# A change to a kernel

A Trainium2 kernel in raw Bass. Each change is traced through the code before it is run; then its result is given, and at the end why.

## The inputs

From the reference program:

~~~python
D_MODEL = 1024
BATCH = 1
SEQ = 512
DEPTH = 1
HEAD_DIM = 64
ROPE_THETA = 10000.0
RMS_EPS = 1e-6
NEG_BIG = -1e30
SWA_HEADS = 8
SWA_KV_HEADS = 2
SWA_WINDOW = 128
SWA_BLOCK = 128
NSA_HEADS = 8
NSA_KV_HEADS = 2
CMP_LEN = 32
CMP_STRIDE = 16
CMP_HIDDEN = 256
SEL_BLOCK = 64
SEL_TOPN = 16
SEL_QCHUNK = 64
NSA_WINDOW = 512
NSA_BLOCK = 128
NSA_N_GATES = 3
KV_W = HEAD_DIM * SWA_KV_HEADS
NKV_W = HEAD_DIM * NSA_KV_HEADS
SPLIT_SIZES = (
    SWA_HEADS * HEAD_DIM, KV_W, KV_W,
    NSA_HEADS * HEAD_DIM,
    NKV_W, NKV_W, NKV_W, NKV_W, NKV_W, NKV_W,
    NSA_HEADS * NSA_N_GATES,
)
IN_WIDTH = sum(SPLIT_SIZES)
MIX_WIDTH = (SWA_HEADS + NSA_HEADS) * HEAD_DIM
PEER_HEADS = 8
N_KEYS = 128
N_EXPERTS = N_KEYS * N_KEYS
PEER_QDIM = 256
PEER_TOPK = 16
PEER_CHUNK = 128
kernel_name = "hymba_swa_sink_nsa_peer_block"
_drawn_inputs = setup_inputs
def setup_inputs(seed: int = 0) -> dict:
    key = jax.random.key(seed)
    ks = jax.random.split(key, 20)
    f32 = jnp.float32
    nrm = lambda k, shape, scale: jax.random.normal(k, shape, f32) * scale
    L = DEPTH
    return {
        "x": nrm(ks[0], (BATCH, SEQ, D_MODEL), 1.0),
        "positions": jnp.broadcast_to(jnp.arange(SEQ, dtype=jnp.int32)[None, :], (BATCH, SEQ)),
        "norm_attn": 1.0 + nrm(ks[1], (L, D_MODEL), 0.02),
        "w_in": nrm(ks[2], (L, D_MODEL, IN_WIDTH), D_MODEL ** -0.5),
        "attn_sinks": nrm(ks[3], (L, SWA_HEADS), 0.5),
        "cmp_k_pos": nrm(ks[4], (L, CMP_LEN, HEAD_DIM), 0.1),
        "cmp_k_w1": nrm(ks[5], (L, CMP_LEN * HEAD_DIM, CMP_HIDDEN), (CMP_LEN * HEAD_DIM) ** -0.5),
        "cmp_k_w2": nrm(ks[6], (L, CMP_HIDDEN, HEAD_DIM), CMP_HIDDEN ** -0.5),
        "cmp_v_pos": nrm(ks[7], (L, CMP_LEN, HEAD_DIM), 0.1),
        "cmp_v_w1": nrm(ks[8], (L, CMP_LEN * HEAD_DIM, CMP_HIDDEN), (CMP_LEN * HEAD_DIM) ** -0.5),
        "cmp_v_w2": nrm(ks[9], (L, CMP_HIDDEN, HEAD_DIM), CMP_HIDDEN ** -0.5),
        "w_out": nrm(ks[10], (L, MIX_WIDTH, D_MODEL), MIX_WIDTH ** -0.5),
        "norm_ffn": 1.0 + nrm(ks[11], (L, D_MODEL), 0.02),
        "peer_w_query": nrm(ks[12], (L, D_MODEL, PEER_HEADS * PEER_QDIM), D_MODEL ** -0.5),
        "peer_sub_keys_1": nrm(ks[13], (L, N_KEYS, PEER_QDIM // 2), (PEER_QDIM // 2) ** -0.5),
        "peer_sub_keys_2": nrm(ks[14], (L, N_KEYS, PEER_QDIM // 2), (PEER_QDIM // 2) ** -0.5),
        "peer_expert_down": nrm(ks[15], (L, N_EXPERTS, D_MODEL), D_MODEL ** -0.5),
        "peer_expert_up": nrm(ks[16], (L, N_EXPERTS, D_MODEL), 0.5),
        "norm_f": 1.0 + nrm(ks[17], (D_MODEL,), 0.02),
    }
def setup_inputs(seed=0):
    import zlib
    import numpy as np
    out = dict(_drawn_inputs(seed))
    spreads = {}
    factors = {'norm_attn': 2.812,
     'attn_sinks': 18.427,
     'cmp_k_pos': 4.063,
     'norm_f': 8.254,
     'cmp_v_pos': 3.284,
     'norm_ffn': 3.609}
    for name, (base, spread) in spreads.items():
        noise = np.random.default_rng([zlib.crc32(name.encode()), seed]).standard_normal(out[name].shape)
        drawn = base * np.exp(spread * noise) if base else spread * noise
        out[name] = __import__('jax').numpy.asarray(drawn.astype(out[name].dtype))
    for name, factor in factors.items():
        out[name] = (out[name] * factor).astype(out[name].dtype)
    return out
~~~

## The kernel

This version passes the check below. Parts that the changes do not touch are left out, as marked.

~~~python
import concourse.bass as bass
from concourse import mybir
from concourse.alu_op_type import AluOpType as ALU
import numpy as np
F32, F32R, BF16, F16 = mybir.dt.float32, mybir.dt.float32r, mybir.dt.bfloat16, mybir.dt.float16
U32, I32 = mybir.dt.uint32, mybir.dt.int32
ACT = mybir.ActivationFunctionType
X_AXIS = mybir.AxisListType.X
P = 128
T, D = 512, 1024
KC, TB = D // P, T // P
DH, HALF = 64, 32
HEADS, GROUPS = 8, 2
HPG = HEADS // GROUPS
COLS = 512
N_GATES = 3 * HEADS
CMP_LEN, CMP_STRIDE, CMP_HIDDEN = 32, 16, 256
NC = (T - CMP_LEN) // CMP_STRIDE + 1
LP = CMP_LEN // 2
CP = NC + 1
PH, NK, TOPK = 8, 128, 16
NEG = -1e30
EPS = 1e-6
TILES_IN, TILES_OUT, TILES_Q = 4, 2, 4
TILES = TILES_IN + TILES_OUT + TILES_Q
TD = 384
TDB = TD // P
GB = 4
NGB = NK // GB
TG = 32
NTG = TD // TG
TL = 2
PSTEP = 4
E_REST = 2 * PH
E_SLOTS = 30
E_DVE = E_SLOTS + 2
E_GATES = E_SLOTS + 4
def early_to(i):
    return E_GATES + (3 * i + 1) // 2
E_LAST = early_to(NTG)
NE = E_LAST + 4
E_UP = early_to(NTG - 3)
GSCALE = 2.0 ** 15
POOL_KEYS = {4: 0, 6: 1, 9: 2, 11: 3, 14: 4, 18: 5, 23: 6, 28: 7}
DR = 4
DH_R = 3
UH = 3
E_TOK = 3
GR = 8
PICKS = PH * TOPK
def pick_order():
    order = [("D", p) for p in range(2 * TOPK)]
    for h in range(PH):
        order += [("U", h * TOPK + k) for k in range(TOPK)]
        if h + 2 < PH:
            order += [("D", (h + 2) * TOPK + k) for k in range(TOPK)]
    return order
ORDER = pick_order()
LAST_D = [max(n for n, u in enumerate(ORDER) if u == ("D", h * TOPK + TOPK - 1)) for h in range(PH)]
def units_by(e):
    if e < NE:
        return max(0, e - 3) * 3 // 5
    last = NK - 4
    start = (NE - 4) * 3 // 5
    return min(len(ORDER), start + -(-(e - NE + 1) * (len(ORDER) - start) // (last - NE)))
TWO_PI = 2.0 * np.pi
PI_A = 6.28125
PI_B = float(np.float32(np.round((TWO_PI - PI_A) * 2.0 ** 19) / 2.0 ** 19))
PI_C = float(np.float32(TWO_PI - PI_A - PI_B))
ROUND = 1.5 * 2.0 ** 23
PI_CLAMP = float(np.nextafter(np.float32(np.pi), np.float32(0)))
SWA, SEL, WIN = range(3)
UNITS = [(qb, br, h) for qb in range(TB) for br in (SWA, SEL, WIN) for h in range(HEADS)]
K_OF = {SWA: 0, SEL: 2, WIN: 3}
STEP_QB = 3 * HEADS
def width(qb, br):
    return min(qb + 1, 2) * P if br == SWA else (qb + 1) * P
def tile_used(i):
    if i < TILES_IN:
        return "pj_done", TB * (i + 1)
    if i < TILES_IN + TILES_OUT:
        return "wo_ps", TB * (i - TILES_IN + 1)
    return "q_ps", 4 * (i - TILES_IN - TILES_OUT + 1)
def f32(ap):
    return ap.bitcast(F32)
def build(nc, x, pos, params, consts, consts_b, consts_h, wts, wgate, w1, w2, subkeys, norms, down, rows, up, y):
    at = [16512]
    def size(shape, dt):
        return int(np.prod(shape[1:])) * (2 if dt in (BF16, F16) else 4)
    def place(name, shape, dt, offset):
        return nc.alloc_sbuf_tensor_at(name, shape, dt, offset=offset)
    def sb(name, shape, dt=F32):
        t = place(name, shape, dt, at[0])
        at[0] += (size(shape, dt) + 31) // 32 * 32
        return t
    xt = sb("xt", [P, TB, D])
    h_hi = sb("h_hi", [P, KC, T], F32R)
    h_lo = sb("h_lo", [P, KC, T], F32R)
    cst = sb("cst", [P, 432])
    ident = cst[:, 0:P]
# ... lines 101 to 107 left out
    g_attn, g_ffn, sinks = prm[:, 0:8], prm[:, 8:16], prm[:, 16:24]
# ... lines 109 to 111 left out
    ssq = sb("ssq", [P, TB])
    ms = sb("ms", [P, TB])
    rt = sb("rt", [P, TB])
    ssq_h = sb("ssq_h", [P, TB, 2])
    rstd = sb("rstd", [P, TB])
    nt = sb("nt", [P, TB])
    base = at[0]
    w_raw = [sb(f"w_raw{i}", [P, KC, COLS]) for i in range(2)]
    w_lo = [place(f"w_lo{i}", [P, KC, COLS], F32R, base + i * 16384) for i in range(2)]
    w_hi = [sb(f"w_hi{i}", [P, KC, COLS], F32R) for i in range(2)]
    q_g1 = place("q_g1", [P, 2, HPG, T], F32, base + 16384)
    after_w = at[0]
    xs = sb("xs", [P, TB, D])
# ... lines 125 to 180 left out
    sk = sb("sk", [P, 2, NK])
# ... lines 182 to 184 left out
    tif = [[sb(f"tif{r}{s}", [P, TB, TOPK]) for s in range(2)] for r in range(2)]
    posn = sb("posn", [P, TB, TOPK], U32)
    pab = [[sb(f"pab{r}{s}", [P, TB, TOPK], U32) for s in range(2)] for r in range(2)]
    hit = [hit_0, [sb(f"hit1{s}", [P, TB, TOPK, TOPK]) for s in range(2)]]
# ... lines 189 to 210 left out
    h_row = sb("h_row", [P, D])
# ... lines 212 to 218 left out
    def up_tile(i):
        u_lo.append(place(f"u_lo{i}", [P, D], F32R, at[0]))
        u_raw.append(sb(f"u_raw{i}", [P, D]))
# ... lines 222 to 242 left out
    junk = place("junk", [P, D], F32, after_w + 16384)
    gates_dram = nc.dram_tensor("gates_dram", (P, NTG, NGB, GB * TG), F32, kind="Internal").ap()
    act_dram = nc.dram_tensor("act_dram", (NE, P, TD), F32, kind="Internal").ap()
    bank = [nc.alloc_psum_tensor(f"bank{i}", [P, 512], F32) for i in range(8)]
    sems = {}
    def S(name):
        if name not in sems:
            sems[name] = nc.alloc_semaphore(name)
        return sems[name]
    x_v = x.rearrange("(b p) d -> b p d", p=P)
    y_v = y.rearrange("(b p) d -> b p d", p=P)
    with nc.Block() as block:
        @block.sync
        def _(sp):
            for b in range(TB):
                sp.dma_start(xt[:, b], x_v[b]).then_inc(S(f"x_loaded{b}"), 16)
                if b == 0:
                    sp.dma_start(cst[:], consts).then_inc(S("cst_loaded"), 16)
# ... lines 261 to 263 left out
            sp.dma_start(wg_raw[:], wgate.rearrange("p (k c) -> p k c", k=KC)).then_inc(S("wg_loaded"), 16)
            def load_down(e):
                if e >= DR:
                    sp.wait_ge(S("pd_done"), e - DR + 1)
                sp.dma_start(d_raw[e % DR][:], down[e].rearrange("p (k e) -> p k e", k=KC))\
                  .then_inc(S(f"d_loaded{e % DR}"), 16)
            for i in range(TILES_IN + TILES_OUT + 2):
                if i >= 2:
                    used, count = tile_used(i - 2)
                    sp.wait_ge(S(used), count)
                if i == TILES_IN + 1:
                    sp.wait_ge(S("s_done"), len(UNITS))
                w_i = wts[i].rearrange("p (k c) -> p k c", k=KC)
                if i == 0:
                    sp.dma_start(w_raw[0][:, 0:KC // 2], w_i[:, 0:KC // 2]).then_inc(S("w0_loaded"), 16)
                    sp.dma_start(w_raw[0][:, KC // 2:], w_i[:, KC // 2:]).then_inc(S("w_loaded0"), 16)
                else:
                    sp.dma_start(w_raw[i % 2][:], w_i).then_inc(S(f"w_loaded{i % 2}"), 16)
                if i == TILES_IN + TILES_OUT:
                    sp.wait_ge(S("mixed_done"), 1)
                    sp.dma_start(sk[:], subkeys.rearrange("p (s k) -> p s k", s=2)).then_inc(S("sk_loaded"), 16)
                    sp.dma_start(h_row[:], norms[1:2].partition_broadcast(P).rearrange("p o d -> p (o d)"))\
                      .then_inc(S("hg_loaded"), 16)
            def load_up(e):
                if e >= DR:
                    sp.wait_ge(S("pu_done"), e - DR + 1)
                sp.dma_start(u_raw[e % DR][:], up[e]).then_inc(S(f"u_loaded{e % DR}"), 16)
            def load_act(e):
                sp.wait_ge(S(f"f_stored{e % 2}"), 16 * (e // 2 + 1))
                if e >= 4:
                    sp.wait_ge(S("w_done"), e - 3)
                sp.dma_start(a_e[e % 4][:], act_dram[e]).then_inc(S(f"a_loaded{e % 4}"), 16)
            def load_gates(n):
                if n == 0:
                    for r in range(2):
                        sp.wait_ge(S(f"ev_stored{r}"), 16 * (NTG // 2))
                if n >= 3:
                    sp.wait_ge(S("w_mul"), (n - 2) * GB)
                sp.dma_start(g_e[n % 3][:].rearrange("p i k t -> p i (k t)"), gates_dram[:, :, n])\
                  .then_inc(S(f"g_loaded{n % 3}"), 16)
            for f in range(NE):
                if f == 0:
                    sp.wait_ge(S("mixed_done"), 1)
                load_down(f)
                if f in (6, 10):
                    i = TILES - 2 + (f == 10)
                    used, count = tile_used(i - 2)
                    sp.wait_ge(S(used), count)
                    sp.dma_start(w_raw[i % 2][:], wts[i].rearrange("p (k c) -> p k c", k=KC))\
                      .then_inc(S(f"w_loaded{i % 2}"), 16)
                if f == E_REST + 4:
                    sp.wait_ge(S("q_ps"), 2 * PH)
                    sp.dma_start(iota_k[:], consts_h.rearrange("p (k t) -> p k t", t=TL))\
                      .then_inc(S("iota_loaded"), 16)
# ... lines 318 to 352 left out
        def _(pool):
            pool.dma_start(w2_sb[:], w2.rearrange("p (k h d) -> p k h d", k=2, h=2)).then_inc(S("w2_loaded"), 16)
            pool.wait_ge(S("w_hi_done"), 1)
            pool.dma_start(w1_sb[1][:], w1[1].rearrange("p (l h) -> p l h", l=LP)).then_inc(S("w1v_loaded"), 16)
            pool.wait_ge(S("hT_ps"), KC)
# ... lines 358 to 364 left out
            def early_low(f):
                pool.wait_ge(S("d_hi_done"), f + 1)
                nc.gpsimd.tensor_tensor(d_lo[f % DR][:], d_raw[f % DR][:], f32(d_hi[f % DH_R][:]), ALU.subtract)\
                    .then_inc(S("f_lo_done"), 1)
            def chosen_keys(hd, s):
                r = hd % 2
                pool.wait_ge(S("hit_eq"), 2 * hd + s + 1)
                nc.gpsimd.tensor_tensor(
                    hit[r][s][:], hit[r][s][:],
                    tif[r][s][:].unsqueeze(2).broadcast_to([P, TB, TOPK, TOPK]), ALU.mult)\
                    .then_inc(S("hit_done"), 1)
            def w_low(i, part):
                k = slice(part * 3, min(part * 3 + 3, KC))
                if i < 8:
                    pool.wait_ge(S("w_hi_done"), i + 1)
                else:
                    pool.wait_ge(S("w_part_hi"), (i - 8) * 3 + part + 1)
                ins = nc.gpsimd.tensor_tensor(w_lo[i % 2][:, k], w_raw[i % 2][:, k], f32(w_hi[i % 2][:, k]),
                                              ALU.subtract)
                ins.then_inc(S("w_part_lo"), 1)
            for part in range(3):
                w_low(6, part)
            for f in range(E_DVE):
                early_low(f)
                if f // 4 < 3 and f % 4 > 0:
                    w_low(7 + f // 4, f % 4 - 1)
                if f in POOL_KEYS:
                    chosen_keys(POOL_KEYS[f], 0)
                if f - 1 in POOL_KEYS:
# ... lines 394 to 404 left out
        def _(act):
            def split_w(i):
                act.wait_ge(S(f"w_loaded{i % 2}"), 16 * (i // 2 + 1))
                if i >= 2:
                    used, count = tile_used(i - 2)
                    act.wait_ge(S(used), count)
                nc.scalar.activation(w_hi[i % 2][:], w_raw[i % 2][:], ACT.Copy).then_inc(S("w_hi_done"), 1)
            def split_w_part(i, part):
                k = slice(part * 3, min(part * 3 + 3, KC))
                if part == 0:
                    act.wait_ge(S(f"w_loaded{i % 2}"), 16 * (i // 2 + 1))
                    used, count = tile_used(i - 2)
                    act.wait_ge(S(used), count)
                nc.scalar.activation(w_hi[i % 2][:, k], w_raw[i % 2][:, k], ACT.Copy).then_inc(S("w_part_hi"), 1)
            def root(b, i):
                act.wait_ge(S("ms_done"), i + 1)
                nc.scalar.activation(rt[:, b:b + 1], ms[:, b:b + 1], ACT.Sqrt).then_inc(S("root_done"), 1)
            def rms(n):
                for b in range(TB):
                    i = n * TB + b
                    if n == 0:
                        act.wait_ge(S(f"x_loaded{b}"), 16)
                    else:
                        act.wait_ge(S("x1_done"), TB + b + 1)
                    if i:
                        act.wait_ge(S("ssq_done"), i)
                    nc.scalar.activation(junk[:], xt[:, b], ACT.Square, accum_out=ssq[:, b:b + 1])\
                      .then_inc(S("ssq_done"), 1)
                    root(b, i)
                    if n == 1 and b == 1:
                        split_w(6)
            def evac_hi(rep, gain):
                for k in range(KC):
                    if rep == 0 and k == KC // 2:
                        act.wait_ge(S("w_loaded0"), 16)
                        nc.scalar.activation(w_hi[0][:, k:], w_raw[0][:, k:], ACT.Copy).then_inc(S("w_hi_done"), 1)
                    act.wait_ge(S("hT_ps"), rep * KC + k + 1)
                    nc.scalar.activation(h_hi[:, k], bank[k][:], ACT.Copy,
                                         **({} if gain is None else {"scale": gain[:, k:k + 1]}))\
                      .then_inc(S("h_hi_done"), 1)
            act.wait_ge(S("one_set"), 1)
            nc.scalar.activation(rt[:, 0:1], nt[:, 0:1], ACT.Sqrt)
            rms(0)
            act.wait_ge(S("wg_loaded"), 16)
            nc.scalar.activation(wg_hi[:], wg_raw[:], ACT.Copy).then_inc(S("wg_hi_done"), 1)
            act.wait_ge(S("w0_loaded"), 16)
            nc.scalar.activation(w_hi[0][:, 0:KC // 2], w_raw[0][:, 0:KC // 2], ACT.Copy).then_inc(S("w0_hi_done"), 1)
            act.wait_ge(S("const_loaded"), 48)
            evac_hi(0, g_attn)
            split_w(1)
            act.wait_ge(S("angles"), 2)
            for i, (dst, src) in enumerate(((sin2, red), (cos2, red2))):
                for half in range(2):
                    nc.scalar.activation(dst[:, :, half], src[:], ACT.Sin,
                                         scale=-1.0 if i == 0 and half == 0 else 1.0).then_inc(S("tables"), 1)
            def evac_T(u):
                n, b = divmod(u, TB)
                act.wait_ge(S("tT_done"), u + 1)
                src = bank[4 + u % 2][:].rearrange("p (j t) -> p j t", j=4)
                if n < 2:
                    nc.scalar.activation(qT[:, n, :, b * P:(b + 1) * P], src, ACT.Copy, scale=DH ** -0.5)\
                      .then_inc(S("evT"), 1)
                else:
                    nc.scalar.activation(kT[:, :, b * P:(b + 1) * P], src, ACT.Copy).then_inc(S("evT"), 1)
            for u in range(16):
                if u >= 1 and u <= 12:
                    evac_T(u - 1)
                if u >= 12:
                    act.wait_ge(S("pj_done"), u + 1)
                    nc.scalar.activation(vnat[:, u - 12], bank[u % 4][:], ACT.Copy).then_inc(S("v_done"), 1)
                if u == 5:
                    split_w(2)
# ... lines 477 to 490 left out
            for g in range(GROUPS):
                rows = slice(DH * g, DH * g + DH)
                nc.scalar.activation(kcT[rows, g, 0:NC], bank[4][rows, 0:NC], ACT.Copy).then_inc(S("kc_done"), 1)
            for s in range(len(UNITS) + 12):
                qb, in_qb = divmod(s, STEP_QB)
                if s < len(UNITS):
# ... lines 497 to 507 left out
                    if in_qb == 15:
                        act.wait_ge(S("c_T"), qb + 1)
                        nc.scalar.activation(c_pT[:], bank[7][:, 256:512].rearrange("p (g t) -> p g t", g=2),
                                             ACT.Copy).then_inc(S("c_pT_done"), 1)
                if 2 <= s < len(UNITS) + 2 and s % 2 == 0:
                    u = s - 2
                    n = width(*UNITS[u][:2])
                    act.wait_ge(S("pT_ps"), u + 1)
                    if u >= 3:
                        act.wait_ge(S("pv_done"), u - 2)
                        act.wait_ge(S("pt_done1"), (u - 3) // 2 + 1)
                    nc.scalar.activation(pt[u % 3][:, 0:n], bank[3][:, 0:n], ACT.Copy).then_inc(S("pt_done0"), 1)
                if in_qb == HEADS + 1 and qb < TB:
                    act.wait_ge(S("es_in_done"), qb + 1)
                    nc.scalar.activation(es[:, qb], es_in[:, qb], ACT.Exp).then_inc(S("es_done"), 1)
            evac_hi(1, None)
            split_w(5)
            nc.scalar.activation(rt[:, 0:1], ms[:, 0:1], ACT.Sqrt)
            rms(1)
            evac_hi(2, g_ffn)
            def d_high(e):
                act.wait_ge(S(f"d_loaded{e % DR}"), 16 * (e // DR + 1))
                if e >= DH_R:
                    act.wait_ge(S("pd_done"), e - DH_R + 1)
                nc.scalar.activation(d_hi[e % DH_R][:], d_raw[e % DR][:], ACT.Copy).then_inc(S("d_hi_done"), 1)
            def early_gelu(f):
                r = f % 2
                act.wait_ge(S("pd_done"), f + 1)
                if f >= 2:
                    act.wait_ge(S(f"f_stored{r}"), 16 * (f // 2))
                nc.scalar.activation(f_act[r][:], bank[6 + r][:, 0:TD], ACT.Gelu).then_inc(S("gelu_done"), 1)
                act.wait_ge(S("gelu_done"), f + 1)
                act.dma_start(act_dram[f], f_act[r][:]).then_inc(S(f"f_stored{r}"), 16)
            def early_step(f):
                if f >= 1:
                    early_gelu(f - 1)
                if f + 2 < NE:
                    d_high(f + 2)
            d_high(0)
            d_high(1)
            for v in range(2 * PH):
                early_step(v)
                act.wait_ge(S("q_ps"), v + 1)
                if v >= 2:
                    act.wait_ge(S("s_ps"), v - 1)
                nc.scalar.activation(q_sb[v % 2][:], bank[v % 2][:], ACT.Copy).then_inc(S("q_done"), 1)
                if v == 0:
                    split_w(7)
# ... lines 556 to 564 left out
            def evac_gates(i, q):
                r = i % 2
                n = i * (TG // PSTEP) + q
                act.wait_ge(S("gate_mm"), n + 1)
                if q == 0 and i >= 2:
                    act.wait_ge(S(f"ev_stored{r}"), 16 * (i // 2))
                src = bank[2 + q % 4][:].rearrange("p (t c) -> p c t", t=PSTEP)
                dst = ev[r][:, :, :, q * PSTEP:(q + 1) * PSTEP].rearrange("p b k t -> p (b k) t")
                nc.scalar.activation(dst, src, ACT.Copy, scale=1.0 / GSCALE).then_inc(S("ev_full"), 1)
            def u_high(e):
                act.wait_ge(S(f"u_loaded{e % DR}"), 16 * (e // DR + 1))
                if e >= UH:
                    act.wait_ge(S("pu_done"), e - UH + 1)
                nc.scalar.activation(u_hi[e % UH][:], u_raw[e % DR][:], ACT.Copy).then_inc(S("u_hi_done"), 1)
            for i in range(NTG):
                for q in range(TG // PSTEP):
# ... lines 581 to 590 left out
            def pick_gelu(e):
                for h in range(PH):
                    if (units_by(e - 1) if e else 0) <= LAST_D[h] < units_by(e):
                        k = slice(h * TOPK, (h + 1) * TOPK)
                        act.wait_ge(S("p_used"), LAST_D[h] + 1)
                        nc.scalar.activation(p_act[:, k], p_dot[:, k], ACT.Gelu).then_inc(S("p_gelu"), 1)
# ... lines 597 to 630 left out
        def _(dve):
            done = [0]
            def link(ins):
                done[0] += 1
                ins.then_inc(S("dve_link"), 1)
                dve.wait_ge(S("dve_link"), done[0])
            V = nc.vector
            def split_w(i):
                dve.wait_ge(S("w_hi_done"), i + 1)
                V.tensor_tensor(w_lo[i % 2][:], w_raw[i % 2][:], f32(w_hi[i % 2][:]), ALU.subtract)\
                 .then_inc(S("w_lo_done"), 1)
            def newton(i, b):
                c = slice(b, b + 1)
                dve.wait_ge(S("root_done"), i + 1)
                link(V.reciprocal(rstd[:, c], rt[:, c]))
                link(V.scalar_tensor_tensor(nt[:, c], rstd[:, c], rstd[:, c], ms[:, c], ALU.mult, ALU.mult))
                link(V.tensor_scalar(nt[:, c], nt[:, c], -0.5, 1.5, ALU.mult, ALU.add))
                link(V.tensor_tensor(rstd[:, c], rstd[:, c], nt[:, c], ALU.mult))
            def rstd_of(i, b):
                c = slice(b, b + 1)
                dve.wait_ge(S("ssq_done"), i + 1)
                V.tensor_scalar(ms[:, c], ssq[:, c], 1.0 / D, EPS, ALU.mult, ALU.add).then_inc(S("ms_done"), 1)
                newton(i, b)
            def scale_rows(n, b):
                rstd_of(n * TB + b, b)
                V.tensor_scalar(xs[:, b], xt[:, b], rstd[:, b:b + 1], None, ALU.mult).then_inc(S("xs_done"), 1)
            def evac_lo(rep, gain):
                for k in range(KC):
                    if rep == 0 and k == KC // 2:
                        dve.wait_ge(S("w_hi_done"), 1)
                        V.tensor_tensor(w_lo[0][:, k:], w_raw[0][:, k:], f32(w_hi[0][:, k:]), ALU.subtract)\
                         .then_inc(S("w_lo_done"), 1)
                    dve.wait_ge(S("h_hi_done"), rep * KC + k + 1)
                    if gain is None:
                        V.tensor_tensor(h_lo[:, k], bank[k][:], f32(h_hi[:, k]), ALU.subtract)\
                         .then_inc(S("h_lo_done"), 1)
                    else:
                        V.scalar_tensor_tensor(h_lo[:, k], bank[k][:], gain[:, k:k + 1], f32(h_hi[:, k]),
                                               ALU.mult, ALU.subtract).then_inc(S("h_lo_done"), 1)
# ... lines 670 to 773 left out
            for s in range(len(UNITS) + 12):
# ... lines 775 to 840 left out
                if s >= 12 and (s - 12) % HEADS == 0 and (s - 12) // HEADS < 3 * TB:
                    finish((s - 12) // HEADS)
            V.tensor_copy(nt[:, 0:1], mixed[:, TB - 1, D - 1:D]).then_inc(S("mixed_done"), 1)
            evac_lo(1, None)
            split_w(5)
            for n in range(2 * TB):
                half, b = divmod(n, TB)
                dve.wait_ge(S("wo_ps"), n + 1)
                o = xt[:, b, half * COLS:(half + 1) * COLS]
                V.tensor_tensor(o, o, bank[n % 4][:], ALU.add).then_inc(S("x1_done"), 1)
                if n >= TB:
                    scale_rows(1, n - TB)
            evac_lo(2, g_ffn)
            dve.wait_ge(S("hg_loaded"), 16)
            link(V.tensor_tensor(h_row[:], h_row[:], xs[:, TDB], ALU.mult))
            LOW = -3.0e38
            def keys_of(hd):
                r = hd % 2
                for s in range(2):
                    dve.wait_ge(S("hit_done"), 2 * hd + s + 1)
                    V.tensor_reduce(key[s][:, :, hd], hit[r][s][:], X_AXIS, ALU.add).then_inc(S("key_done"), 1)
            def top16(vals, idx, src, tmp):
                for b in range(TB):
                    V.max(vals[b][:, 0:8], src[b]).then_inc(S("top_a"), 1)
                top_count[0] += TB
                for b in range(TB):
                    dve.wait_ge(S("top_a"), top_count[0] - TB + b + 1)
                    V.max_index(idx[b][:, 0:8], vals[b][:, 0:8], src[b])
                    V.match_replace(tmp[b], vals[b][:, 0:8], src[b], LOW).then_inc(S("top_b"), 1)
                for b in range(TB):
                    dve.wait_ge(S("top_b"), top_count[0] - TB + b + 1)
                    V.max(vals[b][:, 8:16], tmp[b]).then_inc(S("top_c"), 1)
                for b in range(TB):
                    dve.wait_ge(S("top_c"), top_count[0] - TB + b + 1)
                    last = V.max_index(idx[b][:, 8:16], vals[b][:, 8:16], tmp[b])
                return last
            top_count = [0]
            for hd in range(PH):
                r = hd % 2
                for s in range(2):
# ... lines 881 to 885 left out
                    if hd >= 2:
                        dve.wait_ge(S("hit_done"), 2 * (hd - 2) + s + 1)
                    top16([tv[r][s][:, b] for b in range(TB)], [ti[r][s][:, b] for b in range(TB)],
                          [src[:, b * NK:(b + 1) * NK] for b in range(TB)],
# ... lines 890 to 905 left out
                for s in range(2):
                    V.tensor_tensor(hit[r][s][:].rearrange("p b k r -> p (b k) r"),
                                    pab[r][s][:].rearrange("p b k -> p (b k)").unsqueeze(2)
                                    .broadcast_to([P, TB * TOPK, TOPK]),
                                    iota16.unsqueeze(1).broadcast_to([P, TB * TOPK, TOPK]), ALU.is_equal)\
                     .then_inc(S("hit_eq"), 1)
                if hd >= 1:
                    keys_of(hd - 1)
            link(V.tensor_copy(g_sum[:], score[:, :, :, 0]))
            sv = score[:].rearrange("p b h k -> p (b h) k")
            gv = g_sum[:].rearrange("p b h -> p (b h)").unsqueeze(2).broadcast_to([P, TB * PH, TOPK])
            V.tensor_tensor(sv, sv, gv, ALU.subtract).then_inc(S("score_shift"), 1)
            keys_of(PH - 1)
            dve.wait_ge(S("score_exp"), 1)
            link(V.tensor_reduce(g_sum[:].rearrange("p b h -> p (b h)"), sv, X_AXIS, ALU.add))
            link(V.reciprocal(g_sum[:], g_sum[:]))
# ... lines 922 to 932 left out
            def u_low(e):
                dve.wait_ge(S("u_hi_done"), e + 1)
                V.tensor_tensor(u_lo[e % DR][:], u_raw[e % DR][:], f32(u_hi[e % UH][:]), ALU.subtract)\
                 .then_inc(S("u_lo_done"), 1)
            def d_low(e):
                dve.wait_ge(S("d_hi_done"), e + 1)
                V.tensor_tensor(d_lo[e % DR][:], d_raw[e % DR][:], f32(d_hi[e % DH_R][:]), ALU.subtract)\
                 .then_inc(S("d_lo_done"), 1)
# ... lines 941 to 1027 left out
        def _(pe):
            def transposes(rep, src):
                for b in range(TB):
                    if rep != 1:
                        pe.wait_ge(S("xs_done"), (rep // 2) * TB + b + 1)
                    for k in range(KC):
                        t = nc.tensor.transpose(bank[k][:, b * P:(b + 1) * P], src[:, b, k * P:(k + 1) * P], ident)
                        if b == TB - 1:
                            t.then_inc(S("hT_ps"), 1)
            def mm3(out, a_hi, a_lo, b_hi, b_lo, n, last):
                for j, (a, b) in enumerate(((a_hi, b_hi), (a_hi, b_lo), (a_lo, b_hi))):
                    m = nc.tensor.matmul(out, a, b, start=(n == 0 and j == 0), stop=(n == last and j == 2))
                return m
            pe.wait_ge(S("cst_loaded"), 16)
            transposes(0, xs)
            def rope_T(u):
                pe.wait_ge(S("rope_done"), u + 1)
                if u >= 2:
                    pe.wait_ge(S("evT"), u - 1)
                for j in range(4):
                    t = nc.tensor.transpose(bank[4 + u % 2][:, j * P:(j + 1) * P],
                                            roped[u % 2][:, j * P:(j + 1) * P], ident)
                t.then_inc(S("tT_done"), 1)
# ... lines 1051 to 1100 left out
            def query_keys(s):
                qb, br, h = UNITS[s]
                g, j = divmod(h, HPG)
                n = width(qb, br)
                k0 = (qb + 1) * P - n
                if s >= 3:
                    pe.wait_ge(S("exp_done"), s - 2)
                nc.tensor.matmul(bank[s % 3][:, 0:n], q_of[g][:, 0 if br == SWA else 1, j, qb * P:(qb + 1) * P],
                                 kT[:, K_OF[br], k0:k0 + n], start=True, stop=False)
                mw = n if br == SWA else P
                nc.tensor.matmul(bank[s % 3][:, n - mw:n], ident_b, mask_b[:, 2 * P - mw:2 * P],
                                 start=False, stop=True).then_inc(S("s_done"), 1)
# ... lines 1113 to 1184 left out
                        m = nc.tensor.matmul(bank[7][:, g * 256:(g + 1) * 256], c_pT[:, g],
                                             vbd[:, g].rearrange("p j d -> p (j d)"), start=True, stop=True)
                    m.then_inc(S("c_o"), 1)
            pe.wait_ge(S("mixed_done"), 1)
            transposes(1, mixed)
            for n in range(2 * TB):
                half, b = divmod(n, TB)
                i = TILES_IN + half
                if b == 0:
                    pe.wait_ge(S("w_lo_done"), i + 1)
                if n >= 4:
                    pe.wait_ge(S("x1_done"), n - 3)
                tok = slice(b * P, (b + 1) * P)
                for k in range(KC):
                    if n == 0:
                        pe.wait_ge(S("h_lo_done"), KC + k + 1)
                    m = mm3(bank[n % 4][:], h_hi[:, k, tok], h_lo[:, k, tok],
                            w_hi[i % 2][:, k], w_lo[i % 2][:, k], k, KC - 1)
                m.then_inc(S("wo_ps"), 1)
            pe.wait_ge(S("x1_done"), 2 * TB)
            transposes(2, xs)
            pe.wait_ge(S("sk_loaded"), 16)
            def score_block(e):
                if e < E_DVE:
                    pe.wait_ge(S("f_lo_done"), e + 1)
                else:
                    pe.wait_ge(S("d_lo_done"), e - E_DVE + 1)
                if e >= 2:
                    pe.wait_ge(S("gelu_done"), e - 1)
                for k in range(KC):
                    m = mm3(bank[6 + e % 2][:, 0:TD], d_hi[e % DH_R][:, k], d_lo[e % DR][:, k],
                            h_hi[:, k, 0:TD], h_lo[:, k, 0:TD], k, KC - 1)
                m.then_inc(S("pd_done"), 1)
            def key_scores(v):
                if v >= 4:
                    pe.wait_ge(S("s_free"), v - 3)
                pe.wait_ge(S("q_done"), v + 1)
                for b in range(TB):
                    m = nc.tensor.matmul(bank[2 + v % 4][:, b * NK:(b + 1) * NK],
                                         q_sb[v % 2][:, b * P:(b + 1) * P], sk[:, v % 2], start=True, stop=True)
                m.then_inc(S("s_ps"), 1)
            for v in range(2 * PH):
                i = TILES_IN + TILES_OUT + v // 4
                if v % 4 == 0:
                    pe.wait_ge(S("w_part_lo"), 3 * (v // 4 + 1))
                if v >= 2:
                    pe.wait_ge(S("q_done"), v - 1)
                for k in range(KC):
                    if v == 0:
                        pe.wait_ge(S("h_lo_done"), 2 * KC + k + 1)
                    c = slice((v % 4) * P, (v % 4 + 1) * P)
                    m = mm3(bank[v % 2][:], w_hi[i % 2][:, k, c], w_lo[i % 2][:, k, c],
                            h_hi[:, k], h_lo[:, k], k, KC - 1)
                m.then_inc(S("q_ps"), 1)
                if v >= 1:
                    key_scores(v - 1)
                score_block(v)
            key_scores(2 * PH - 1)
            for f in range(E_REST, E_GATES):
                if f == E_SLOTS:
                    pe.wait_ge(S("gate_done"), 1)
                    pe.wait_ge(S("key_done"), 2 * PH)
                    for n, src in enumerate((score, key[0], key[1])):
                        for b in range(TDB):
# ... lines 1249 to 1271 left out
            def add_expert(e, b, half):
                tok = slice(b * P, (b + 1) * P)
                for j, (w, u) in enumerate(((w_hi_e, u_hi[e % UH]), (w_hi_e, u_lo[e % DR]), (w_lo_e, u_hi[e % UH]))):
                    m = nc.tensor.matmul(bank[2 * b + half][:], w[e % 3][:, tok], u[:, half * COLS:(half + 1) * COLS],
                                         start=(e == 0 and j == 0), stop=(e == NK - 1 and j == 2))
                return m
# ... lines 1278 to 1317 left out
def kernel(x, positions, norm_attn, w_in, attn_sinks, cmp_k_pos, cmp_k_w1, cmp_k_w2, cmp_v_pos, cmp_v_w1,
# ... lines 1319 to 1354 left out
    ins = [nc.dram_tensor(k, v.shape, mybir.dt.from_np(v.dtype), kind="ExternalInput").ap() for k, v in arrays.items()]
    y = nc.dram_tensor("y", (T, D), F32, kind="ExternalOutput").ap()
# ... lines 1357 to 1360 left out
~~~

## The check

Each version is built for the chip and then run in the instruction-level simulator with its race detector on. The run must end, and the outputs must be finite and agree with the reference within bounds. A version can fail by a data race, a semaphore race, a deadlock, NaN or inf, wrong values, a read of memory that it has not written, or a refusal by the build. The simulator fills memory that was never written with NaN and refuses most reads of bytes that still belong to an earlier tile.

## Change 1, to the kernel above

~~~diff
--- before.py
+++ after.py
@@ -31,8 +31,9 @@
 NTG = TD // TG
 TL = 2
 PSTEP = 4
-E_REST = 2 * PH
-E_SLOTS = 30
+E_AHEAD = 2
+E_REST = 2 * PH + E_AHEAD
+E_SLOTS = 32
 E_DVE = E_SLOTS + 2
 E_GATES = E_SLOTS + 4
 def early_to(i):
@@ -41,7 +42,7 @@
 NE = E_LAST + 4
 E_UP = early_to(NTG - 3)
 GSCALE = 2.0 ** 15
-POOL_KEYS = {4: 0, 6: 1, 9: 2, 11: 3, 14: 4, 18: 5, 23: 6, 28: 7}
+POOL_KEYS = {6: 0, 8: 1, 11: 2, 13: 3, 16: 4, 20: 5, 25: 6}
 DR = 4
 DH_R = 3
 UH = 3
@@ -268,6 +269,13 @@
                 sp.dma_start(d_raw[e % DR][:], down[e].rearrange("p (k e) -> p k e", k=KC))\
                   .then_inc(S(f"d_loaded{e % DR}"), 16)
             for i in range(TILES_IN + TILES_OUT + 2):
+                if i == TILES_IN + TILES_OUT:
+                    sp.wait_ge(S("mixed_done"), 1)
+                    for e in range(DR):
+                        load_down(e)
+                    sp.dma_start(h_row[:], norms[1:2].partition_broadcast(P).rearrange("p o d -> p (o d)"))\
+                      .then_inc(S("hg_loaded"), 16)
+                    sp.dma_start(sk[:], subkeys.rearrange("p (s k) -> p s k", s=2)).then_inc(S("sk_loaded"), 16)
                 if i >= 2:
                     used, count = tile_used(i - 2)
                     sp.wait_ge(S(used), count)
@@ -279,11 +287,6 @@
                     sp.dma_start(w_raw[0][:, KC // 2:], w_i[:, KC // 2:]).then_inc(S("w_loaded0"), 16)
                 else:
                     sp.dma_start(w_raw[i % 2][:], w_i).then_inc(S(f"w_loaded{i % 2}"), 16)
-                if i == TILES_IN + TILES_OUT:
-                    sp.wait_ge(S("mixed_done"), 1)
-                    sp.dma_start(sk[:], subkeys.rearrange("p (s k) -> p s k", s=2)).then_inc(S("sk_loaded"), 16)
-                    sp.dma_start(h_row[:], norms[1:2].partition_broadcast(P).rearrange("p o d -> p (o d)"))\
-                      .then_inc(S("hg_loaded"), 16)
             def load_up(e):
                 if e >= DR:
                     sp.wait_ge(S("pu_done"), e - DR + 1)
@@ -302,11 +305,10 @@
                 sp.dma_start(g_e[n % 3][:].rearrange("p i k t -> p i (k t)"), gates_dram[:, :, n])\
                   .then_inc(S(f"g_loaded{n % 3}"), 16)
             for f in range(NE):
-                if f == 0:
-                    sp.wait_ge(S("mixed_done"), 1)
-                load_down(f)
-                if f in (6, 10):
-                    i = TILES - 2 + (f == 10)
+                if f >= DR:
+                    load_down(f)
+                if f in (8, 12):
+                    i = TILES - 2 + (f == 12)
                     used, count = tile_used(i - 2)
                     sp.wait_ge(S(used), count)
                     sp.dma_start(w_raw[i % 2][:], wts[i].rearrange("p (k c) -> p k c", k=KC))\
@@ -382,12 +384,11 @@
                 ins = nc.gpsimd.tensor_tensor(w_lo[i % 2][:, k], w_raw[i % 2][:, k], f32(w_hi[i % 2][:, k]),
                                               ALU.subtract)
                 ins.then_inc(S("w_part_lo"), 1)
-            for part in range(3):
-                w_low(6, part)
             for f in range(E_DVE):
                 early_low(f)
-                if f // 4 < 3 and f % 4 > 0:
-                    w_low(7 + f // 4, f % 4 - 1)
+                n, part = divmod(f - E_AHEAD, 4)
+                if 0 <= n < 3 and part > 0:
+                    w_low(7 + n, part - 1)
                 if f in POOL_KEYS:
                     chosen_keys(POOL_KEYS[f], 0)
                 if f - 1 in POOL_KEYS:
@@ -419,20 +420,12 @@
             def root(b, i):
                 act.wait_ge(S("ms_done"), i + 1)
                 nc.scalar.activation(rt[:, b:b + 1], ms[:, b:b + 1], ACT.Sqrt).then_inc(S("root_done"), 1)
-            def rms(n):
-                for b in range(TB):
-                    i = n * TB + b
-                    if n == 0:
-                        act.wait_ge(S(f"x_loaded{b}"), 16)
-                    else:
-                        act.wait_ge(S("x1_done"), TB + b + 1)
-                    if i:
-                        act.wait_ge(S("ssq_done"), i)
-                    nc.scalar.activation(junk[:], xt[:, b], ACT.Square, accum_out=ssq[:, b:b + 1])\
-                      .then_inc(S("ssq_done"), 1)
-                    root(b, i)
-                    if n == 1 and b == 1:
-                        split_w(6)
+            def squares_of(b, i):
+                if i:
+                    act.wait_ge(S("ssq_done"), i)
+                nc.scalar.activation(junk[:], xt[:, b], ACT.Square, accum_out=ssq[:, b:b + 1])\
+                  .then_inc(S("ssq_done"), 1)
+                root(b, i)
             def evac_hi(rep, gain):
                 for k in range(KC):
                     if rep == 0 and k == KC // 2:
@@ -444,7 +437,9 @@
                       .then_inc(S("h_hi_done"), 1)
             act.wait_ge(S("one_set"), 1)
             nc.scalar.activation(rt[:, 0:1], nt[:, 0:1], ACT.Sqrt)
-            rms(0)
+            for b in range(TB):
+                act.wait_ge(S(f"x_loaded{b}"), 16)
+                squares_of(b, b)
             act.wait_ge(S("wg_loaded"), 16)
             nc.scalar.activation(wg_hi[:], wg_raw[:], ACT.Copy).then_inc(S("wg_hi_done"), 1)
             act.wait_ge(S("w0_loaded"), 16)
@@ -522,14 +517,30 @@
                     nc.scalar.activation(es[:, qb], es_in[:, qb], ACT.Exp).then_inc(S("es_done"), 1)
             evac_hi(1, None)
             split_w(5)
-            nc.scalar.activation(rt[:, 0:1], ms[:, 0:1], ACT.Sqrt)
-            rms(1)
-            evac_hi(2, g_ffn)
             def d_high(e):
                 act.wait_ge(S(f"d_loaded{e % DR}"), 16 * (e // DR + 1))
                 if e >= DH_R:
                     act.wait_ge(S("pd_done"), e - DH_R + 1)
                 nc.scalar.activation(d_hi[e % DH_R][:], d_raw[e % DR][:], ACT.Copy).then_inc(S("d_hi_done"), 1)
+            def f_high(b):
+                for half in range(2):
+                    act.wait_ge(S("f_T"), 2 * b + half + 1)
+                    nc.scalar.activation(h_hi[:, 4 * half:4 * half + 4, b * P:(b + 1) * P],
+                                         bank[2 + 2 * (b % 3) + half][:].rearrange("p (k t) -> p k t", k=4), ACT.Copy)\
+                      .then_inc(S("f_hi"), 1)
+            for e in range(DH_R):
+                d_high(e)
+            nc.scalar.activation(rt[:, 0:1], ms[:, 0:1], ACT.Sqrt)
+            for b in range(TB):
+                if b == TB - 1:
+                    f_high(b - 1)
+                act.wait_ge(S("x1_done"), TB + b + 1)
+                squares_of(b, TB + b)
+                if b == 0:
+                    split_w(6)
+                elif b < TB - 1:
+                    f_high(b - 1)
+            f_high(TB - 1)
             def early_gelu(f):
                 r = f % 2
                 act.wait_ge(S("pd_done"), f + 1)
@@ -541,12 +552,12 @@
             def early_step(f):
                 if f >= 1:
                     early_gelu(f - 1)
-                if f + 2 < NE:
+                if DH_R <= f + 2 < NE:
                     d_high(f + 2)
-            d_high(0)
-            d_high(1)
+            for f in range(E_AHEAD):
+                early_step(f)
             for v in range(2 * PH):
-                early_step(v)
+                early_step(E_AHEAD + v)
                 act.wait_ge(S("q_ps"), v + 1)
                 if v >= 2:
                     act.wait_ge(S("s_ps"), v - 1)
@@ -843,22 +854,50 @@
             V.tensor_copy(nt[:, 0:1], mixed[:, TB - 1, D - 1:D]).then_inc(S("mixed_done"), 1)
             evac_lo(1, None)
             split_w(5)
+            def f_low(b):
+                for half in range(2):
+                    dve.wait_ge(S("f_hi"), 2 * b + half + 1)
+                    hs = slice(4 * half, 4 * half + 4), slice(b * P, (b + 1) * P)
+                    V.tensor_tensor(h_lo[:, hs[0], hs[1]], bank[2 + 2 * (b % 3) + half][:].rearrange("p (k t) -> p k t", k=4),
+                                    f32(h_hi[:, hs[0], hs[1]]), ALU.subtract).then_inc(S("f_lo"), 1)
+            def first_query_low(v):
+                c = slice(v * P, (v + 1) * P)
+                if v == 0:
+                    dve.wait_ge(S("w_hi_done"), 7)
+                V.tensor_tensor(w_lo[0][:, :, c], w_raw[0][:, :, c], f32(w_hi[0][:, :, c]), ALU.subtract)\
+                 .then_inc(S("w6_lo"), 1)
             for n in range(2 * TB):
                 half, b = divmod(n, TB)
                 dve.wait_ge(S("wo_ps"), n + 1)
                 o = xt[:, b, half * COLS:(half + 1) * COLS]
-                V.tensor_tensor(o, o, bank[n % 4][:], ALU.add).then_inc(S("x1_done"), 1)
-                if n >= TB:
-                    scale_rows(1, n - TB)
-            evac_lo(2, g_ffn)
-            dve.wait_ge(S("hg_loaded"), 16)
-            link(V.tensor_tensor(h_row[:], h_row[:], xs[:, TDB], ALU.mult))
+                V.tensor_tensor(o, o, bank[n % 2][:], ALU.add).then_inc(S("x1_done"), 1)
+                if half == 1:
+                    if b >= 1:
+                        f_low(b - 1)
+                    rstd_of(TB + b, b)
+                    dve.wait_ge(S("hg_loaded"), 16)
+                    to = xs[:, b] if b < TDB else h_row[:]
+                    V.scalar_tensor_tensor(to, xt[:, b], rstd[:, b:b + 1], h_row[:], ALU.mult, ALU.mult)\
+                     .then_inc(S("xs_done"), 1)
+                    if b == 1:
+                        first_query_low(0)
+            f_low(TB - 1)
+            for v in range(1, 4):
+                first_query_low(v)
             LOW = -3.0e38
             def keys_of(hd):
                 r = hd % 2
                 for s in range(2):
                     dve.wait_ge(S("hit_done"), 2 * hd + s + 1)
                     V.tensor_reduce(key[s][:, :, hd], hit[r][s][:], X_AXIS, ALU.add).then_inc(S("key_done"), 1)
+            def last_keys():
+                r = (PH - 1) % 2
+                for s in range(2):
+                    dve.wait_ge(S("hit_eq"), 2 * (PH - 1) + s + 1)
+                    V.tensor_tensor(hit[r][s][:], hit[r][s][:],
+                                    tif[r][s][:].unsqueeze(2).broadcast_to([P, TB, TOPK, TOPK]), ALU.mult)\
+                     .then_inc(S("hit_done"), 1)
+                keys_of(PH - 1)
             def top16(vals, idx, src, tmp):
                 for b in range(TB):
                     V.max(vals[b][:, 0:8], src[b]).then_inc(S("top_a"), 1)
@@ -915,7 +954,7 @@
             sv = score[:].rearrange("p b h k -> p (b h) k")
             gv = g_sum[:].rearrange("p b h -> p (b h)").unsqueeze(2).broadcast_to([P, TB * PH, TOPK])
             V.tensor_tensor(sv, sv, gv, ALU.subtract).then_inc(S("score_shift"), 1)
-            keys_of(PH - 1)
+            last_keys()
             dve.wait_ge(S("score_exp"), 1)
             link(V.tensor_reduce(g_sum[:].rearrange("p b h -> p (b h)"), sv, X_AXIS, ALU.add))
             link(V.reciprocal(g_sum[:], g_sum[:]))
@@ -1185,6 +1224,17 @@
                         m = nc.tensor.matmul(bank[7][:, g * 256:(g + 1) * 256], c_pT[:, g],
                                              vbd[:, g].rearrange("p j d -> p (j d)"), start=True, stop=True)
                     m.then_inc(S("c_o"), 1)
+            def f_transposes(b):
+                pe.wait_ge(S("xs_done"), TB + b + 1)
+                if b == TB - 1:
+                    pe.wait_ge(S("f_lo"), 2)
+                src = xs[:, b] if b < TDB else h_row[:]
+                for half in range(2):
+                    for j in range(4):
+                        k = 4 * half + j
+                        t = nc.tensor.transpose(bank[2 + 2 * (b % 3) + half][:, j * P:(j + 1) * P],
+                                                src[:, k * P:(k + 1) * P], ident)
+                    t.then_inc(S("f_T"), 1)
             pe.wait_ge(S("mixed_done"), 1)
             transposes(1, mixed)
             for n in range(2 * TB):
@@ -1192,18 +1242,17 @@
                 i = TILES_IN + half
                 if b == 0:
                     pe.wait_ge(S("w_lo_done"), i + 1)
-                if n >= 4:
-                    pe.wait_ge(S("x1_done"), n - 3)
+                if n >= 2:
+                    pe.wait_ge(S("x1_done"), n - 1)
                 tok = slice(b * P, (b + 1) * P)
                 for k in range(KC):
                     if n == 0:
                         pe.wait_ge(S("h_lo_done"), KC + k + 1)
-                    m = mm3(bank[n % 4][:], h_hi[:, k, tok], h_lo[:, k, tok],
+                    m = mm3(bank[n % 2][:], h_hi[:, k, tok], h_lo[:, k, tok],
                             w_hi[i % 2][:, k], w_lo[i % 2][:, k], k, KC - 1)
                 m.then_inc(S("wo_ps"), 1)
-            pe.wait_ge(S("x1_done"), 2 * TB)
-            transposes(2, xs)
-            pe.wait_ge(S("sk_loaded"), 16)
+                if n > TB:
+                    f_transposes(n - TB - 1)
             def score_block(e):
                 if e < E_DVE:
                     pe.wait_ge(S("f_lo_done"), e + 1)
@@ -1212,6 +1261,8 @@
                 if e >= 2:
                     pe.wait_ge(S("gelu_done"), e - 1)
                 for k in range(KC):
+                    if e == 0 and k % 4 == 0:
+                        pe.wait_ge(S("f_lo"), 2 * TDB - 1 + k // 4)
                     m = mm3(bank[6 + e % 2][:, 0:TD], d_hi[e % DH_R][:, k], d_lo[e % DR][:, k],
                             h_hi[:, k, 0:TD], h_lo[:, k, 0:TD], k, KC - 1)
                 m.then_inc(S("pd_done"), 1)
@@ -1223,22 +1274,28 @@
                     m = nc.tensor.matmul(bank[2 + v % 4][:, b * NK:(b + 1) * NK],
                                          q_sb[v % 2][:, b * P:(b + 1) * P], sk[:, v % 2], start=True, stop=True)
                 m.then_inc(S("s_ps"), 1)
+            score_block(0)
+            f_transposes(TB - 1)
+            score_block(1)
+            pe.wait_ge(S("sk_loaded"), 16)
             for v in range(2 * PH):
                 i = TILES_IN + TILES_OUT + v // 4
-                if v % 4 == 0:
-                    pe.wait_ge(S("w_part_lo"), 3 * (v // 4 + 1))
+                if v < 4:
+                    pe.wait_ge(S("w6_lo"), v + 1)
+                elif v % 4 == 0:
+                    pe.wait_ge(S("w_part_lo"), 3 * (v // 4))
                 if v >= 2:
                     pe.wait_ge(S("q_done"), v - 1)
                 for k in range(KC):
-                    if v == 0:
-                        pe.wait_ge(S("h_lo_done"), 2 * KC + k + 1)
+                    if v == 0 and k % 4 == 0:
+                        pe.wait_ge(S("f_lo"), 2 * TB - 1 + k // 4)
                     c = slice((v % 4) * P, (v % 4 + 1) * P)
                     m = mm3(bank[v % 2][:], w_hi[i % 2][:, k, c], w_lo[i % 2][:, k, c],
                             h_hi[:, k], h_lo[:, k], k, KC - 1)
                 m.then_inc(S("q_ps"), 1)
                 if v >= 1:
                     key_scores(v - 1)
-                score_block(v)
+                score_block(E_AHEAD + v)
             key_scores(2 * PH - 1)
             for f in range(E_REST, E_GATES):
                 if f == E_SLOTS:
~~~

### Trace

1. Hunks in diff order.
 - Constants: `E_AHEAD = 2`, E_REST 18, E_SLOTS 32, so E_DVE 34, E_GATES 36, NE 58. POOL_KEYS moves by two and loses head 7.
 - SP: four `load_down` calls, h_row and sk move ahead of tile 6. The late weight tiles load at f 8 and 12.
 - Pool: `w_low(6, ...)` goes; tiles 7 to 9 shift by `f - E_AHEAD`.
 - ACT: `rms` becomes `squares_of`. New `f_high` reads banks 2 to 7, writes h_hi and increments `f_hi`. `d_high(0..2)` comes earlier, and `early_step` is offset.
 - DVE: new `f_low` (waits `f_hi`, increments `f_lo`), `first_query_low` (`w6_lo`) and `last_keys`. The gain is folded into xs and h_row. The output projection uses `bank[n % 2]`.
 - PE: new `f_transposes` (`f_T`), two-bank projection, score blocks 0 and 1 ahead of the queries, new waits on `f_lo` and `w6_lo`.

2. Projection banks. PE at n writes `bank[n % 2]` after `x1_done >= n-1`. For n=2 that is 1, so the add of n=0 has read bank 0. For n=7 it is 6, so the add of n=5 has read bank 1. Closed by `pe.wait_ge(S("x1_done"), n - 1)`.

3. Transposes. `f_transposes(b)` for b=0,1,2 follows n=5,6,7 and uses banks 2/3, 4/5 and 6/7; b=3 reuses 2/3 after `f_lo >= 2`. Does `f_high` overwrite mixed data in h_hi that PE still needs? Block b is last read at n=4+b, ahead of its transposes. The Trainium skill's TensorE page says matmuls start and complete in program order, so `f_T` implies that those reads are over. `score_block(0)` writes bank 6 after `f_lo >= 5`, which is block 2's first half read out. That holds too.

4. Can the three engines progress through the second half? The counts on entry: rep 0 left ssq_done, ms_done, root_done and xs_done at 4, and the printed code increments `ms_done` only in `rstd_of`.
 First trip, b=0. DVE at n=4 adds, making x1_done 5, and enters `rstd_of(4, 0)`, waiting `ssq_done >= 5`. ACT passes `x1_done >= 5` and runs `squares_of(0, 4)`, making ssq_done 5. Its `root(0, 4)` waits `ms_done >= 5`. DVE supplies 5, ACT supplies root_done 5, and DVE finishes `newton`. After `hg_loaded` it writes xs block 0, making xs_done 5. ACT runs `split_w(6)` behind wo_ps 4 and tile 6's load. This trip ends.

5. Second trip, b=1. PE finishes n=5 after `x1_done >= 4`, making wo_ps 6, then runs `f_transposes(0)` after `xs_done >= 5`; f_T reaches 2. PE continues to n=6.
 DVE at n=5 adds, making x1_done 6. With half=1 and b=1 the next lines are `if b >= 1: f_low(b - 1)`, then `rstd_of(TB + b, b)`. So DVE first stands at `dve.wait_ge(S("f_hi"), 1)`.
 ACT at b=1: `if b == TB - 1` is false, `x1_done >= 6` passes, and `squares_of(1, 5)` runs. It waits `ssq_done >= 5`, issues the Square, making ssq_done 6, and calls `root(b, i)`. That is `act.wait_ge(S("ms_done"), 6)`. Only after it returns does `elif b < TB - 1: f_high(b - 1)` run, the first increment of `f_hi`.

6. Is there another source for either value? `ms_done` 6 comes from `rstd_of(5, 1)`, which DVE issues after `f_low(0)`. `f_hi` 1 comes from `f_high(0)`, which ACT issues after `root(1, 5)`. Is an earlier `f_high` possible? At b=0 ACT takes `split_w(6)`; the special early call at the top is only for b=3. `f_hi` is a name that the diff introduces, with its only increment inside `f_high`. The waits sit in each engine's own instruction stream, so neither later producer can be reached. ACT waits on DVE and DVE on ACT, with values 6 and 1 that never arrive.

7. The rest stalls behind this. PE at n=6 passes `x1_done >= 5` and finishes; `f_transposes(1)` then waits `xs_done >= 6`, which DVE never gives. SP waits `wo_ps >= 8` for tile 7. No timing breaks the cycle, since it depends only on program order.

8. Remaining places, briefly.
 - w_lo counts: Pool gives 3 increments per tile from tile 7, and PE waits 3, 6, 9 at v=4, 8, 12. These agree.
 - `last_keys`: DVE has passed `hit_done >= 14` in `keys_of(6)`, so its own two increments make 15 and 16 unambiguously.
 - h_row at b=3 is multiplied elementwise in place, after blocks 0 to 2 used the gain; PE reads it after `xs_done >= 8`.
 - SP: load_down(8) waits `pd_done >= 5`, then q_ps 4, both reached by v=3, ahead of tile 8's use at v=8.
 - The early d_raw, h_row and sk loads now follow `mixed_done` alone, while `transposes(1, mixed)` still reads mixed. Whether the addresses overlap lies in left-out lines, so this stays open.

9. Weighing. The certain fault is the cycle of steps 5 and 6: `f_low(0)` ahead of `rstd_of(5, 1)` on DVE, against `root(1, 5)` ahead of `f_high(0)` on ACT. It is met on every schedule, in the second block after the projection. The only earlier candidate is the unseen overlap of step 8, which is merely possible. The forecast is a deadlock.

Verdict before the run: it deadlocks (chance of passing: 2 in 100).

### Result

The version deadlocked.

~~~text
DeadlockException: Deadlock detected!
simulate(): machine quiescent with 62 timeline(s) still parked — deadlock:
  core 0 I-1035: parked on SemWait { wait: SyncWait { sync_type: semaphore, id: 154, ant_name: Some("d_hi_done"), wait_mode: sem_ge_imm, wait_value: Some(4), wait_reg: None }, receive_overhead_ns: 35 }
  core 0 I-10440: parked on SemWait { wait: SyncWait { sync_type: semaphore, id: 213, ant_name: Some("xs_done"), wait_mode: sem_ge_imm, wait_value: Some(6), wait_reg: None }, receive_overhead_ns: 29 }
[cut]
~~~

## Trying a fix

Steps 5 and 6 found it: `xs_done` 6 is PE's wait in `f_transposes(1)`; `d_hi_done` 4 is Pool's in `early_low(3)`, behind stuck ACT. The message is cut there. `f_high(b - 1)` must precede `squares_of`; moving it keeps DVE's early `f_low`.

~~~diff
--- before.py
+++ after.py
@@ -533,5 +533,5 @@
             nc.scalar.activation(rt[:, 0:1], ms[:, 0:1], ACT.Sqrt)
             for b in range(TB):
-                if b == TB - 1:
+                if b >= 1:
                     f_high(b - 1)
                 act.wait_ge(S("x1_done"), TB + b + 1)
@@ -539,6 +539,4 @@
                 if b == 0:
                     split_w(6)
-                elif b < TB - 1:
-                    f_high(b - 1)
             f_high(TB - 1)
             def early_gelu(f):
~~~

For b=1, ACT now needs only `f_T` 2, which PE supplies after n=5 and `xs_done` 5. Then `f_hi` 2 frees `f_low(0)`, and `ssq_done` 6 and `ms_done` 6 follow; b=2 repeats this, b=3 is unchanged. No count or address moves. The remaining risk is a race or a wait in the left-out lines that the deadlock hid, such as the early loads or the shifted Pool schedule. Passing is likely. Chance of passing: 82 in 100.

The patched version passed the check.

The patched version passed, so the cycle was the fault; it was not run on a chip. The patch cures it. "`f_high(b - 1)` must precede `squares_of`" is too strong: preceding `root` suffices, and moving DVE's `f_low` behind `rstd_of` would also do. Given up at b=1 and 2 is the Square's overlap with the wait for `f_T`. The change's other hunks were not tested alone.

## Why change 1 failed

The rule comes from the code: each engine's stream stops at its waits, so two engines that each await an increment the other issues later never move. In the kernel before the change, `rms(1)` had the same `root`, but DVE's `scale_rows` waited on no ACT evacuation first. A chip would hang too (not run); the Trainium skill's page on debugging hangs names unsatisfiable semaphore waits as a cause.

The trace in hindsight. Steps 5 and 6 decided it, and they hold; step 7's stall of PE is in the message.

Step 8 left one doubt resting on left-out placement lines: whether the early loads overlap `mixed`. The patched version keeps those loads and the check raised no race there.

To carry over. When an interleaving puts a new cross-engine wait ahead of an existing producer, write both engines' instruction orders for every trip whose order differs, including waits inside helpers such as `root`, and check that the waits close no cycle: of two increments that two engines await from each other, at least one must be issued ahead of its own engine's wait for the other.
